# A change to a kernel

A Trainium2 kernel in Tile for eight cores. Each change is traced through the code before it is run; then its result is given, and at the end why.

## The inputs

From the reference program:

~~~python
D_MODEL = 1024
BATCH = 1
SEQ = 512
DEPTH = 2
GRID_W = 64
CTX_LEN = 256
N_MIXERS = 2
N_ATTN_LAYERS = (DEPTH + 1) // 2
N_SSM_LAYERS = DEPTH // 2
HEAD_DIM = 128
N_HEADS = D_MODEL // HEAD_DIM
N_KV_HEADS = 2
KV_REP = N_HEADS // N_KV_HEADS
Q_BLOCK = 128
ROPE_THETA = 10000.0
SSM_GROUP = 16
SSM_GROUPS = D_MODEL // SSM_GROUP
SSM_STATE = 64
STEP_MIN = 1e-3
STEP_MAX = 1e-1
D_FF = 2816
CONV_W = 3
N_MOD = 6
EPS = 1e-6
kernel_name = "hybrid_attn_s5_convffn_dit"
~~~

The reference program's inputs, by name, type and shape, before any split over the cores:

~~~text
x: bfloat16 [1, 512, 1024]
c: bfloat16 [1, 1024]
ctx: bfloat16 [1, 256, 1024]
c_ctx: bfloat16 [1024]
w_mod: bfloat16 [2, 1024, 6144]
b_mod: bfloat16 [2, 6144]
g_pre_mix: bfloat16 [2, 1024]
g_post_mix: bfloat16 [2, 1024]
g_pre_ffn: bfloat16 [2, 1024]
g_post_ffn: bfloat16 [2, 1024]
w_qkv: bfloat16 [1, 1024, 1536]
q_norm_g: bfloat16 [1, 128]
k_norm_g: bfloat16 [1, 128]
w_o: bfloat16 [1, 1024, 1024]
ssm_lambda_re: bfloat16 [1, 2, 64, 64]
ssm_lambda_im: bfloat16 [1, 2, 64, 64]
ssm_log_step: bfloat16 [1, 2, 64]
ssm_b_re: bfloat16 [1, 2, 64, 64, 16]
ssm_b_im: bfloat16 [1, 2, 64, 64, 16]
ssm_c_re: bfloat16 [1, 2, 64, 16, 64]
ssm_c_im: bfloat16 [1, 2, 64, 16, 64]
ssm_d: bfloat16 [1, 1024]
w_glu_a: bfloat16 [1, 1024, 1024]
w_glu_b: bfloat16 [1, 1024, 1024]
w_up: bfloat16 [2, 1024, 5632]
conv_w: bfloat16 [2, 3, 5632]
conv_b: bfloat16 [2, 5632]
w_down: bfloat16 [2, 2816, 1024]
~~~

## The kernel

This version passes the check below. Parts that the changes do not touch are left out, as marked.

~~~python
import math
import numpy as np
import concourse.bass as bass
from concourse import mybir
F32 = mybir.dt.float32
F16 = mybir.dt.float16
BF = mybir.dt.bfloat16
I32 = mybir.dt.int32
ACT = mybir.ActivationFunctionType
ALU = mybir.AluOpType
AX = mybir.AxisListType
GROUPS = [list(range(8))]
CORES = ("core_a", "core_b", "hbm")
EPS = 1e-6
KT = 8
NCTX, NLAT = 32, 64
FW = (128, 128, 96)
CTX, LAT = 0, 1
NS = (NCTX, NLAT)
# ... lines 20 to 34 left out
def _consts():
    f16 = np.float16
    ident = np.eye(128, dtype=f16)
# ... lines 38 to 48 left out
    ang = np.concatenate([row[:, None] * freq, col[:, None] * freq], axis=-1).T
# ... lines 50 to 54 left out
    c32 = np.concatenate([np.tile(pf[None], (64, 1)), np.tile(pb[None], (64, 1))]).astype(np.float32)
    return np.ascontiguousarray(c16), np.ascontiguousarray(c32)
class K:
    def __init__(self, tc, ins, out):
        self.tc, self.nc, self.ins, self.out = tc, tc.nc, ins, out
        self.uid = 0
        self.ut = {}
        self.pl, self.uid_mm = None, 0
        self.L = None
# ... lines 64 to 67 left out
    def table(self, name):
        self.nc.scalar.preload_act_table_set(name)
    def act(self, out, in_, func, **kw):
        return self.nc.scalar.activation(out, in_, func, **kw)
    def t(self, shape, dt, name, tag=None, pool=None, **kw):
        self.uid += 1
        pool = pool or self.sb
        return pool.tile(shape, dt, name=f"{name}_{self.uid}", tag=tag or f"{name}_{self.uid}", **kw)
    def rt(self, shape, dt, tag, pool=None):
        self.uid += 1
        return (pool or self.rot_pool).tile(shape, dt, name=f"{tag}_{self.uid}", tag=tag, bufs=2)
    def e2(self, shape, dt):
        self.uid += 1
        return self.E.tile(shape, dt, name=f"e2_{self.uid}", tag="e2", bufs=4)
    def ps(self):
        self.uid += 1
        if self.pl is not None and self.uid_mm % 7 >= 3:
            p = self.pl.tile([128, 512], F32, name=f"mx_{self.uid}", tag="mx", bufs=4)
        else:
            p = self.pp.tile([128, 512], F32, name=f"mm_{self.uid}", tag="mm", bufs=3)
        self.uid_mm += 1
        return p
    def ps2(self):
        self.uid += 1
        return self.pe.tile([128, 1024], F32, name=f"pair_{self.uid}", tag="pair", bufs=2)
    def psx(self):
# ... lines 94 to 104 stand in the diff
            i = cc.remote_dma_broadcast_einops(out, in_, remote_sem=r, **{kind: pat})
            cc.wait_inc(r, i, acquire=[out])
    def block(self, outs):
        return self.tc.collective(replica_groups=GROUPS, shared_outs=outs, sems=len(outs))
    def send(self, cc, i, out, in_, kind):
        pat = {"repeat": "R p f -> S p R f", "rearrange": "R p S f -> S p R f"}[kind]
        n = cc.remote_dma_broadcast_einops(out, in_, remote_sem=cc.sems[i], **{kind: pat})
        cc.wait_inc(cc.sems[i], n, acquire=[out])
    def warm(self, n):
        p = self.psx()
        for _ in range(n):
            self.nc.tensor.matmul(p[:], lhsT=self.ones[:], rhs=self.wtile[:], start=True, stop=True)
    def allgather(self, out, in_):
        self.coll(out, in_, "repeat", "R p f -> S p R f")
    def alltoall(self, out, in_):
        self.coll(out, in_, "rearrange", "R p S f -> S p R f")
    def evac(self, i, out, in_):
        if i % 2 == 0:
            return self.nc.vector.tensor_copy(out, in_)
        return self.act(out, in_, ACT.Identity)
    def run(self):
        tc, nc = self.tc, self.nc
        E = mybir.EngineType
        with tc.sbuf_pool(name="sb", bufs=1) as self.sb, tc.sbuf_pool(name="rot", bufs=2) as self.rot_pool, \
                tc.psum_pool(name="pp", bufs=1) as self.pp, \
# ... lines 130 to 170 stand in the diff
            for s in (CTX, LAT):
                self.ffn_end(0, s)
            self.table("silu_and_others")
            self.ssm()
            self.table("natural_log_exp_and_others")
            self.glu_end()
            self.table("silu_and_others")
            self.warm(9)
            self.drain(self.ffn_up(1, LAT))
            self.warm(8)
            self.table("natural_log_exp_and_others")
            self.ffn_down(1, LAT)
            self.ffn_end(1, LAT)
    def drain(self, g):
        for _ in g:
            pass
    def load(self, out, in_, gate=None, eng=None):
        d = (eng or self.nc.sync).dma_start(out=out, in_=in_)
        if gate is not None:
            self.sync(d, gate)
        return d
    def setup(self):
        nc, ins, t = self.nc, self.ins, self.t
# ... lines 194 to 196 left out
        self.H = H = (slice(0, 64), slice(64, 128))
        aq, gq = nc.scalar, nc.gpsimd
# ... lines 199 to 203 left out
        for i, v in enumerate((EPS, 16 * EPS, math.pi / 2)):
            nc.vector.memset(self.eps[:, i:i + 1], v)
        self.cvec = t([128, 2], BF, "cvec")
        self.load(self.cvec[:, 0:1], ins["c_ctx"].rearrange("(p f) -> p f", f=1), eng=aq)
        self.load(self.cvec[:, 1:2], ins["c"].rearrange("o (p f) -> p (o f)", f=1), eng=aq)
        wm0 = self.wm0 = t([128, 6144], BF, "wm0", tag="wm")
        self.load(wm0[:, 0:2048], ins["w_mod"][0][:, 0:2048])
        self.lst = t([128, 8], BF, "lst")
# ... lines 212 to 221 stand in the diff
        self.xo = [xo[64:96, :], xo[0:64, :]]
        for s, nm in ((LAT, "x"), (CTX, "ctx")):
            self.load(self.xo[s], ins[nm][0][bass.ds(pid * NS[s], NS[s]), :])
        self.load(self.c32[:], k32[:])
        vr1 = t([96, 128], BF, "vr1", pool=self.E)
        self.load(vr1[:], ins["b_mod"].rearrange("l (m p) -> (l m) p", p=128))
        vr2 = t([67, 128], BF, "vr2", pool=self.E)
        for j, nm in enumerate(("g_pre_mix", "g_post_mix", "g_pre_ffn", "g_post_ffn")):
            self.load(vr2[16 * j:16 * j + 16, :], ins[nm].rearrange("l (k p) -> (l k) p", p=128))
        for j, nm in enumerate(("q_norm_g", "k_norm_g", "ssm_d")):
            self.load(vr2[64 + j:65 + j, :], ins[nm][:, :])
        self.ident, self.rotm, self.perm = (self.c16[:, a:b] for a, b in ((0, 128), (128, 256), (256, 352)))
        self.rope = t([128, 1024], F16, "rope", pool=self.E)
# ... lines 235 to 237 left out
    def columns_mm(self):
        nc = self.nc
        p = self.pcol = self.ps()
        nc.tensor.matmul(p[:, 0:96], lhsT=self.vr1[:], rhs=self.ident[0:96, 0:96], start=True, stop=True)
        nc.tensor.matmul(p[:, 128:195], lhsT=self.vr2[:], rhs=self.ident[0:67, 0:67], start=True, stop=True)
    def columns_copy(self):
# ... lines 244 to 248 left out
        self.gq = t([128, 2], F32, "gq")
        nc.vector.tensor_scalar(self.gq[:, 0:1], self.gT[:, 64:65], 128 ** -0.5, None, ALU.mult)
        nc.vector.tensor_copy(self.gq[:, 1:2], self.gT[:, 65:66])
# ... lines 252 to 255 left out
    def load_qk(self, gate):
        ins, t, pid = self.ins, self.t, self.pid
        self.wqkv = t([128, KT, 3, 128], BF, "wqkv", pool=self.E)
        wq = ins["w_qkv"][0].rearrange("(k p) n -> p k n", p=128)
        kv = (pid // 4) * 128
        for i, o in ((1, kv + 1024), (0, pid * 128), (2, kv + 1280)):
            self.load(self.wqkv[:, :, i, :], wq[:, :, bass.ds(o, 128)], gate)
        H = self.H
        for i in range(2):
            for d in range(2):
                self.load(self.raw[H[d], i], ins[("ssm_b_re", "ssm_b_im")[i]][0][d].rearrange("g n c -> n g c"), gate)
                self.load(self.crow[:, i, d, :], ins[("ssm_c_re", "ssm_c_im")[i]][0][d].rearrange("g c n -> (g c) n"), gate)
    def bulk(self, gate):
        nc, ins, t, pid, H = self.nc, self.ins, self.t, self.pid, self.H
        self.load(self.rope[:], self.k16[:, 352:], gate)
        self.load(self.wm0[:, 2048:6144], ins["w_mod"][0][:, 2048:6144], gate)
        self.wo_w = t([128, 8, 1024], BF, "wo", tag="w16")
        src = ins["w_o"][0].rearrange("(k p) n -> p k n", p=128)
        for h in range(2):
            self.load(self.wo_w[:, 4 * h:4 * h + 4], src[:, 4 * h:4 * h + 4], gate)
# ... lines 276 to 282 stand in the diff
            for ft in range(3):
                o, b, w = pid * 352 + (2816 * h + 128 * ft), 24 * h + 8 * ft, FW[ft]
                self.load(vr3[b:b + 6, 0:w], ins["conv_w"].rearrange("l t f -> (l t) f")[:, bass.ds(o, w)], gate)
                self.load(vr3[b + 6:b + 8, 0:w], ins["conv_b"][:, bass.ds(o, w)], gate)
    def load_ffn(self, l, gate):
        ins, t, pid = self.ins, self.t, self.pid
        wu = t([128, KT, 2, 352], BF, "wu", tag="wu")
        src = ins["w_up"][l].rearrange("(k p) n -> p k n", p=128)
        for h in (1, 0):
            self.load(wu[:, :, h, :], src[:, :, bass.ds(pid * 352 + 2816 * h, 352)], gate)
        wd = t([128, 3, 1024], BF, "wd", tag="wd")
        self.load(wd[:, 0:2, :], ins["w_down"][l][0:256, :].rearrange("(k p) n -> p k n", p=128), gate)
        self.load(wd[0:96, 2, :], ins["w_down"][l][256:352, :], gate)
        self.wu.append(wu)
        self.wd.append(wd)
    def conv_cols(self):
        nc = self.nc
        self.cv = self.t([128, 48], F32, "cv")
        p = self.psx()
        nc.tensor.matmul(p[:, 0:48], lhsT=self.vr3[:], rhs=self.ident[0:48, 0:48], start=True, stop=True)
        nc.vector.tensor_copy(self.cv[:], p[:, 0:48])
    def entry(self):
        nc, t, H = self.nc, self.t, self.H
        V = nc.vector
        self.raw = t([128, 2, 8, 16], BF, "raw")
        self.crow = t([128, 2, 2, 64], BF, "crow")
        self.modT = t([128, 2, 2, 6, 8], F32, "modT")
        self.G, self.S, self.PM = {}, {}, {}
        self.ev = [None, None]
        self.table("silu_and_others")
        silu = self.silu = t([128, 2], F16, "silu")
        self.act(silu[:], self.cvec[:], ACT.Silu)
        self.table("natural_log_exp_and_others")
        dt = t([128, 8], F32, "dt", pool=self.E)
        W = t([128, 3, 8], F32, "ssw", pool=self.E)
        self.warm(8)
        self.mod_gemv(0, 0, 2, self.wm0)
# ... lines 320 to 343 stand in the diff
            o = (64, 0)[s]
            for k in range(KT):
# ... lines 346 to 365 stand in the diff
        with self.block([self.ev[0][:], self.ev[1][:]]) as cc:
            for s in range(2):
                n = NS[s]
                v3 = lambda a: a.rearrange("p (k n) -> p k n", n=n)
                bk = lambda a: a[:, s, :].unsqueeze(2).to_broadcast([128, KT, n])
                h = t([128, KT, n], F16, "h", tag="h%d" % s, bufs=2)
# ... lines 372 to 386 stand in the diff
        pv = p[:, 0:(m1 - m0) * 16].rearrange("p (c s) -> p c s", s=2)
        for c in range((m1 - m0) * 8):
            o = (m0 * 8 + c) * 128
            nc.tensor.matmul(pv[:, c, :], lhsT=wm[:, o:o + 128], rhs=self.silu[:], start=True, stop=True)
        self.pend = (l, m0, m1, pv)
    def mod_send(self):
        nc, t = self.nc, self.t
        l, m0, m1, pv = self.pend
        nm = m1 - m0
        mine = t([128, 2, nm * 8], F32, "modp")
        cp = nc.vector.tensor_copy(mine[:], pv.rearrange("p c s -> p s c"))
        every = t([128, 8, 2 * nm * 8], F32, "mode", tag="mode")
        self.allgather(every[:], mine[:].rearrange("p s c -> p (s c)"))
        self.pend = (l, m0, m1, every)
        return cp
    def mod_finish(self):
        nc, t = self.nc, self.t
        l, m0, m1, every = self.pend
        nm = m1 - m0
        red = t([128, 2, nm, 8], F32, "modr")
        nc.vector.reduce_sum(red[:].rearrange("p s m k -> p (s m k)"), every[:].rearrange("p r f -> p f r"), axis=AX.X)
        for s in range(2):
            nc.vector.tensor_add(self.modT[:, l, s, m0:m1, :], red[:, s], self.bT[:, l, m0:m1, :])
        if m0 <= 1 < m1:
            self.pre_vec(l, 0)
        if m0 <= 4 < m1:
            self.pre_vec(l, 1)
        for i, m in ((0, 2), (1, 5)):
            if m0 <= m < m1:
                pm = self.PM[l, i] = t([128, 2, 8], F32, "PM")
                for s in range(2):
                    nc.vector.tensor_mul(pm[:, s], self.modT[:, l, s, m, :], self.g(1 + 2 * i, l))
# ... lines 419 to 423 left out
        self.S[l, i] = self.modT[:, l, :, 3 * i, :]
    def rsqrt(self, out, in_, scale, eps=0):
        P = in_.shape[0]
# ... lines 427 to 430 left out
    def qkv(self):
# ... lines 432 to 434 left out
        def proj(s, which, p):
            n = NS[s]
            ev = self.ev[s][:].rearrange("p r (k n) -> p r k n", n=n)
            for k in range(KT):
                i = nc.tensor.matmul(p[:, 0:8 * n].rearrange("p (r n) -> p r n", n=n), lhsT=self.wqkv[:, k, which, :], rhs=ev[:, :, k, :], start=(k == 0), stop=(k == KT - 1))
            return i
# ... lines 441 to 462 left out
        def norm(p, which, rb, N):
            qn = t([128, N], F16, "qn", pool=self.E)
            nc.vector.scalar_tensor_tensor(qn[:], p, self.gq[:, which:which + 1], rb, ALU.mult, ALU.mult)
            return qn
        def rope(qn):
            p3 = self.ps()
            nc.tensor.matmul(p3[:], lhsT=self.rotm, rhs=qn[:], start=True, stop=True)
            a = self.rt([128, 512], F16, "ra", self.E)
            b = self.rt([128, 512], F16, "rbb", self.E)
            nc.vector.tensor_mul(a[:], qn[:], self.cos)
            nc.vector.tensor_mul(b[:], p3[:], self.sin)
            q = t([128, 512], F16, "qr", pool=self.E)
            nc.vector.tensor_add(q[:], a[:], b[:])
            return q
        def diag(m):
            nc.vector.reciprocal(m[:, 2:3], m[:, 1:2])
            dg = self.rt([128, 128], F16, "dgp", self.E)
            nc.vector.tensor_scalar(dg[:], self.ident, m[:, 2:3], None, ALU.mult)
            return dg
        def soften(pr, m, p):
            self.act(pr, p, ACT.Exp, bias=m[:, 0:1], accum_out=m[:, 1:2])
# ... lines 484 to 490 stand in the diff
        rc = stat(sc)
# ... lines 492 to 501 stand in the diff
        cs = [slice(256 * i, 256 * i + 256) for i in range(2)]
        prc = t([128, 512], F16, "prc", pool=self.E)
        for i in range(2):
            nc.tensor.matmul(psc[:, cs[i]], lhsT=self.qT[CTX][:, 128 * i:128 * i + 128], rhs=self.kT[CTX][:], start=True, stop=True)
        proj(LAT, 0, pl[1][:, 0:512])
        for i in range(2):
            nc.vector.tensor_reduce(mc[i][:, 0:1], psc[:, cs[i]], axis=AX.X, op=ALU.max, negate=True)
        rk = stat(sk)
        sq = square(pl[1][:, 0:512])
        for i in range(2):
            soften(prc[:, cs[i]], mc[i], psc[:, cs[i]])
        kn = norm(pl[0][:, 0:512], 1, rk[:], 512)
        rq = stat(sq)
        self.kT[LAT] = rope(kn)
        dc = [diag(m) for m in mc]
        values(LAT)
        qn = norm(pl[1][:, 0:512], 0, rq[:], 512)
        self.qT[LAT] = rope(qn)
        p = self.ps()
        for i in range(4):
            nc.tensor.matmul(p[:, 128 * i:128 * i + 128], lhsT=prc[:, 128 * i:128 * i + 128], rhs=dc[i // 2][:], start=True, stop=True)
        pTc = t([128, 4, 128], F16, "pTc", pool=self.E)
        self.act(pTc[:].rearrange("p a b -> p (a b)"), p[:], ACT.Identity)
        turn_values(2, 6)
        ms, prs, pts, sp = {}, {}, {}, {}
        def scores(i):
            q = self.qT[LAT][:, 128 * i:128 * i + 128]
            p = sp[i] = self.ps2()
            nc.tensor.matmul(p[:, 256:512], lhsT=q, rhs=self.kT[CTX][:], start=True, stop=True)
            nc.tensor.matmul(p[:, 512:1024], lhsT=q, rhs=self.kT[LAT][:], start=True, stop=True)
# ... lines 532 to 539 stand in the diff
        def mix_ctx():
            p = self.psx()
            for i in range(2):
                for kt in range(2):
# ... lines 544 to 585 stand in the diff
        p = self.ps()
        for m in range(8):
            for k in range(KT):
                self.wo_last = nc.tensor.matmul(p[:, m * n:(m + 1) * n], lhsT=self.wo_w[:, k, 128 * m:128 * m + 128], rhs=self.orecv[s][:, k, :], start=(k == 0), stop=(k == KT - 1))
        self.pwo[s] = p[:, 0:8 * n]
    def stat(self, sq, n, eps=0):
        nc = self.nc
        p = self.ps()
        for k in range(KT):
            nc.tensor.matmul(p[:, 0:n], lhsT=self.ones[:], rhs=sq[:, k * n:(k + 1) * n], start=(k == 0), stop=(k == KT - 1))
        rb = self.rt([128, n], BF, "rstd%d" % n)
        self.rsqrt(rb[:], p[:, 0:n], 1.0 / 1024, eps)
        return rb
    def boundary(self, s, z, PM, G, S, eps):
        nc, t = self.nc, self.t
        n = NS[s]
        v3 = lambda a: a.rearrange("p (k n) -> p k n", n=n)
        bk = lambda a: a[:, s, :].unsqueeze(2).to_broadcast([128, KT, n])
        bt = lambda a: a.unsqueeze(1).to_broadcast([128, KT, n])
        sq = self.rt([128, KT * n], BF, "bsq%d" % n)
        self.act(sq[:], z, ACT.Square)
        zm = self.rt([128, KT * n], BF, "zm%d" % n)
        nc.vector.tensor_tensor(v3(zm[:]), v3(z), bk(PM), ALU.mult)
        rb = self.stat(sq, n, eps)
        nc.vector.tensor_tensor(v3(zm[:]), v3(zm[:]), bt(rb[:]), ALU.mult)
        xn = t([128, KT * n], F32, "xn", tag="x%d" % s, bufs=2)
        nc.vector.tensor_add(xn[:], self.x[s][:], zm[:])
        self.x[s] = xn
        sq2 = self.rt([128, KT * n], BF, "bsq%d" % n)
        self.act(sq2[:], xn[:], ACT.Square)
        yield 1
        xg = self.rt([128, KT * n], BF, "zm%d" % n)
        nc.vector.tensor_tensor(v3(xg[:]), v3(xn[:]), bk(G), ALU.mult)
        rb2 = self.stat(sq2, n)
        nc.vector.tensor_tensor(v3(xg[:]), v3(xg[:]), bt(rb2[:]), ALU.mult)
        self.h = t([128, KT, n], F16, "h", tag="h%d" % s, bufs=2)
        nc.vector.tensor_tensor(self.h[:], v3(xg[:]), bk(S), ALU.add)
    def gather_h(self, s):
        n = NS[s]
        ev = self.t([128, 8, KT * n], F16, "ev", tag="ev%d" % s)
        self.allgather(ev[:], self.h[:].rearrange("p k n -> p (k n)"))
        self.ev[s] = ev
    def ffn_up(self, l, s):
        nc, t = self.nc, self.t
        n = NS[s]
        N = 8 * n
        ev = self.ev[s][:].rearrange("p r (k n) -> p r k n", n=n)
        ut = self.ut[s] = t([128, 3, N], BF, "ut", tag="ut%d" % s)
        todo = []
        def gate(ft, ys):
# ... lines 636 to 639 left out
        for ft in range(3):
            w = FW[ft]
            ys = []
            for h in (1, 0):
                p = self.ps()
                for k in range(KT):
                    mm = nc.tensor.matmul(p[0:w, 0:N].rearrange("p (r n) -> p r n", n=n), lhsT=self.wu[l][:, k, h, 128 * ft:128 * ft + w], rhs=ev[:, :, k, :], start=(k == 0), stop=(k == KT - 1))
# ... lines 647 to 660 left out
    def late_loads(self, gate):
        ins, t = self.ins, self.t
        self.wg = []
        for nm in ("w_glu_b", "w_glu_a"):
# ... lines 665 to 669 left out
    def ffn_down(self, l, s):
        nc, t = self.nc, self.t
        n = NS[s]
        N = 8 * n
        rec = [t([128, 8, 4 * n], BF, "dr", tag="dr%d" % s, bufs=2, pool=self.L) for _ in range(2)]
        with self.block([rec[0][:], rec[1][:]]) as cc:
            for half in range(2):
                send = t([128, 8, 4, n], BF, "ds", tag="ds", bufs=2, pool=self.L)
                for mm in range(4):
                    m = 4 * half + mm
                    p = self.ps()
                    for ft in range(3):
                        w = FW[ft]
                        nc.tensor.matmul(p[:, 0:N], lhsT=self.wd[l][0:w, ft, 128 * m:128 * m + 128], rhs=self.ut[s][0:w, ft, :], start=(ft == 0), stop=(ft == 2))
                    self.evac(mm, send[:, :, mm, :], p[:, 0:N].rearrange("p (r n) -> p r n", n=n))
                self.send(cc, half, rec[half][:], send[:].rearrange("p r m n -> p r (m n)"), "rearrange")
        if l == 0 and s == CTX:
            self.rec = {}
        self.rec[s] = rec
    def ffn_end(self, l, s):
# ... lines 690 to 695 left out
        if l == 0:
            if s == CTX:
                self.u = []
            self.drain(self.boundary(s, p[:, 0:8 * n], self.PM[0, 1], self.G[1, 0], self.S[1, 0], 0))
            u = t([128, 8, n], F16, "u", pool=self.L)
            self.alltoall(u[:], self.h[:])
            self.u.append(u)
# ... lines 703 to 705 left out
        sq = self.rt([128, KT * n], BF, "bsq%d" % n)
        self.act(sq[:], z, ACT.Square)
        zm = self.rt([128, KT * n], BF, "zm%d" % n)
        nc.vector.tensor_tensor(v3(zm[:]), v3(z), self.PM[1, 1][:, s, :].unsqueeze(2).to_broadcast([128, KT, n]), ALU.mult)
        rb = self.stat(sq, n)
        xb = self.rt([128, KT * n], BF, "bsq%d" % n)
        allx = [t([64, 8, 512], BF, "allx", tag=tg) for tg in ("w16", "wm")]
        out = self.out[0].rearrange("(r t) d -> t r d", r=8)
        with self.block([a[:] for a in allx]) as cc:
            for half in range(2):
                h = slice(256 * half, 256 * half + 256)
                nc.vector.tensor_tensor(v3(zm[:, h]), v3(zm[:, h]), rb[:].unsqueeze(1).to_broadcast([128, 4, n]), ALU.mult)
                nc.vector.tensor_add(xb[:, h], self.x[s][:, h], zm[:, h])
                p = self.ps()
                for k in range(4):
                    kk = 4 * half + k
                    nc.tensor.matmul(p[0:64, 128 * k:128 * k + 128], lhsT=xb[:, kk * n:(kk + 1) * n], rhs=self.ident, start=True, stop=True)
                fin = self.rt([64, 512], BF, "sl")
                self.evac(1, fin[:], p[0:64, :])
# ... lines 725 to 839 stand in the diff
        nc, t, H = self.nc, self.t, self.H
        V = nc.vector
        uc, ul = (u[:].rearrange("p a b -> p (a b)") for u in self.u)
        U = self.U
        e = 0
        for u, q in ((uc, slice(0, 16)), (ul, slice(32, 64))):
            u3 = u.rearrange("p (q j) -> p q j", j=16)
            for jb in range(4):
                p = self.ps()
                for jj in range(4):
                    last = nc.tensor.matmul(p[q, 128 * jj:128 * jj + 128], lhsT=u3[:, :, 4 * jb + jj], rhs=self.ident, start=True, stop=True)
                self.evac(e, U[q, :, 4 * jb:4 * jb + 4, :].rearrange("p g j c -> p j g c"), p[q].rearrange("p (j g c) -> p j g c", g=8, c=16))
                e += 1
        self.load_ffn(1, last)
        ub = t([128, 8, 2, 96], F16, "ub", tag="dr1", bufs=2, pool=self.L)
        for gb in range(4):
            p = self.ps()
# ... lines 857 to 860 left out
            self.evac(gb, ub[:, 2 * gb:2 * gb + 2].rearrange("p a b c -> p (a b c)"), p[:, 0:384])
        Y = t([32, 16, 8, 16], BF, "Y", tag="ds", bufs=2, pool=self.L)
        St = t([128, 2, 8, 32], F16, "St", pool=self.L)
# ... lines 864 to 873 left out
        po = [self.ps() for _ in range(4)]
# ... lines 875 to 880 left out
        def scan(b):
            gs = slice(4 * b, 4 * b + 4)
# ... lines 883 to 891 left out
        def turned(b):
            gs = slice(4 * b, 4 * b + 4)
# ... lines 894 to 898 left out
        def states(b, ha, hb):
            gs = slice(4 * b, 4 * b + 4)
# ... lines 901 to 919 left out
        py = self.ps()
# ... lines 921 to 924 left out
        gs = self.rt([128, 8, 64], BF, "bsq64")
# ... lines 926 to 948 left out
    def glu_end(self):
        self.drain(self.boundary(LAT, self.z2[:], self.PM[1, 0], self.G[1, 1], self.S[1, 1], 1))
# ... lines 951 to 953 left out
~~~

## The check

Each version is built for the chip and then run in the instruction-level simulator with its race detector on. The run must end, and the outputs must be finite and agree with the reference within bounds. A version can fail by a data race, a semaphore race, a deadlock, NaN or inf, wrong values, a read of memory that it has not written, or a refusal by the build. The simulator fills memory that was never written with NaN and refuses most reads of bytes that still belong to an earlier tile. Tile gives a tile its slot at its first write; tiles of one tag take their slots in the order in which the code first writes them, while other ready work may be reordered; a deadlock over slots is found when the kernel is built.

## Change 1, to the kernel above

~~~diff
--- before.py
+++ after.py
@@ -94,11 +94,7 @@
         self.uid += 1
         return self.pp.tile([128, 512], F32, name=f"pre_{self.uid}", tag="pre", bufs=1)
     def psk(self):
-        return self.psx() if self.pl is None else self.ps()
-    def fill(self, n):
-        for _ in range(n):
-            if next(self.gen, None) is None:
-                break
+        return self.ps()
     def coll(self, out, in_, kind, pat):
         with self.tc.collective(replica_groups=GROUPS, shared_outs=[out], sems=1) as cc:
             (r,) = cc.sems
@@ -130,41 +126,52 @@
                 tc.manual_schedule(engines={E.PE, E.DVE, E.Activation, E.SP, E.Pool}):
           with tc.sbuf_pool(name="early", bufs=1) as self.E, tc.psum_pool(name="pe", bufs=1) as self.pe:
             self.setup()
-            self.gen = self.ssm_gen()
             self.entry()
             self.qkv()
+            V, P = nc.vector, nc.gpsimd
+            self.products(P, (2,))
+            self.weights_sum(1)
+            for b in range(2):
+                for r in range(2):
+                    self.turn_weights(b, r)
             next(self.bc)
-            self.fill(3)
-            self.warm(6)
+            self.warm(3)
             self.wo(LAT)
             self.drain(self.bc)
             self.gather_h(CTX)
             bl = self.boundary(LAT, self.pwo[LAT], self.PM[0, 0], self.G[0, 1], self.S[0, 1], 0)
             next(bl)
-            self.fill(2)
+            self.products(V, (3,), (0,))
+            for g in range(4):
+                self.kernel(g)
             self.drain(bl)
             self.gather_h(LAT)
-            self.fill(2)
             self.table("silu_and_others")
           with tc.sbuf_pool(name="late", bufs=1, reuse_waits="tile") as self.L, \
                   tc.psum_pool(name="pl", bufs=1, reuse_waits="tile") as self.pl:
             up = self.ffn_up(0, CTX)
-            next(up)
-            self.fill(1)
             self.drain(up)
             self.mod_gemv(1, 0, 6, self.wm1)
             self.mod_send()
-            self.fill(6)
+            self.products(V, (3,), (1,))
+            self.weights_sum(2)
+            for r in range(2):
+                self.turn_weights(2, r)
             up = self.ffn_up(0, LAT)
             next(up)
             self.ffn_down(0, CTX)
             next(up)
-            self.fill(2)
             self.drain(up)
             self.table("natural_log_exp_and_others")
-            self.fill(200)
+            self.products(V, (3,), (2, 3))
+            self.weights_sum(3)
+            self.scan_coefficients()
+            self.ffn_down(0, LAT)
+            for r in range(2):
+                self.turn_weights(3, r)
+            for g in range(4, 8):
+                self.kernel(g)
             self.toeplitz()
-            self.ffn_down(0, LAT)
             self.mod_finish()
             self.U = self.t([64, 8, 16, 16], F16, "U", tag="ds", bufs=2, pool=self.L)
             nc.vector.memset(self.U[:], 0.0)
@@ -212,10 +219,10 @@
         self.lam = t([128, 2, 8], BF, "lam")
         self.c32 = t([128, n32.shape[1]], F32, "c32", pool=self.E)
         for d in range(2):
+            for i, nm in enumerate(("ssm_lambda_im", "ssm_lambda_re")):
+                self.load(self.lam[H[d], 1 - i, :], ins[nm][0][d].rearrange("g n -> n g"), eng=gq)
+        for d in range(2):
             self.load(self.lst[H[d], :], ins["ssm_log_step"][0][d:d + 1, :].to_broadcast([64, 8]), eng=gq)
-        for i, nm in enumerate(("ssm_lambda_re", "ssm_lambda_im")):
-            for d in range(2):
-                self.load(self.lam[H[d], i, :], ins[nm][0][d].rearrange("g n -> n g"), eng=gq)
         self.c16 = t([128, 352], F16, "c16")
         self.load(self.c16[:], k16[:, 0:352])
         xo = t([96, 1024], BF, "xo", pool=self.E)
@@ -276,7 +283,6 @@
         self.wu, self.wd = [], []
         self.load_ffn(0, gate)
         self.wm1 = self.t([128, 6144], BF, "wm1", tag="wm")
-        self.load(self.wm1[:], self.ins["w_mod"][1], gate)
         self.vr3 = vr3 = t([48, 128], BF, "vr3", pool=self.E)
         nc.vector.memset(vr3[:], 0.0)
         for h in range(2):
@@ -320,24 +326,11 @@
         g = self.mod_send()
         self.load_qk(g)
         self.act(dt[:], self.lst[:], ACT.Exp)
-        P = nc.gpsimd
-        P.tensor_mul(W[:, 0], self.lam[:, 0], dt[:])
-        P.tensor_mul(W[:, 1], self.lam[:, 1], dt[:])
+        V.tensor_mul(W[:, 0], self.lam[:, 0], dt[:])
+        V.tensor_mul(W[:, 1], self.lam[:, 1], dt[:])
         self.reduce_angle(W[:, 1], W[:, 1], 8)
-        P.tensor_scalar(W[:, 2], W[:, 1], 16.0, None, ALU.mult)
-        self.reduce_angle(W[:, 2], W[:, 2], 8)
-        b = lambda i, w: W[:, i].unsqueeze(2).to_broadcast([128, 8, w])
-        c = lambda a, w: self.c32[:, a:a + w].unsqueeze(1).to_broadcast([128, 8, w])
-        mag = self.mag = t([128, 8, 34], F32, "mag")
-        P.tensor_tensor(mag[:], b(0, 34), c(0, 34), ALU.mult)
-        ang = self.ang = t([128, 2, 8, 82], F32, "ang")
-        P.tensor_tensor(ang[:, 0, :, 0:34], b(1, 34), c(0, 34), ALU.mult)
-        P.tensor_tensor(ang[:, 0, :, 34:82], b(2, 48), c(34, 48), ALU.mult)
-        f0, f1 = (ang[:, i].rearrange("p b c -> p (b c)") for i in range(2))
-        self.reduce_angle(f0, f0, 656)
-        self.S_rot, self.C_rot = ang[:, 0, :, 34:82], ang[:, 1, :, 34:82]
-        rbs, xr = [], []
-        px = []
+        self.reduce_angle(W[:, 2], W[:, 1], 8, 16.0)
+        rbs, xr, px = [], [], []
         for s in range(2):
             n = NS[s]
             p = self.ps()
@@ -346,20 +339,32 @@
                 nc.tensor.matmul(p[:, k * n:(k + 1) * n], lhsT=self.xo[s][:, 128 * k:128 * k + 128], rhs=self.ident[o:o + n, o:o + n], start=True, stop=True)
             px.append(p)
         self.columns_mm()
-        self.x = [t([128, KT * n], F32, "x0", tag="x%d" % s, bufs=2) for s, n in enumerate(NS)]
         sqs = [self.rt([128, KT * n], BF, "bsq%d" % n) for n in NS]
         for s in range(2):
-            w, w1 = KT * NS[s], KT * NS[1 - s]
-            self.act(sqs[s][:], px[s][:, 0:w], ACT.Square)
-            V.tensor_copy(self.x[1 - s][:], px[1 - s][:, 0:w1])
+            self.act(sqs[s][:], px[s][:, 0:KT * NS[s]], ACT.Square)
         for s in range(2):
             rbs.append(self.stat(sqs[s], NS[s]))
+        b = lambda i, w: W[:, i].unsqueeze(2).to_broadcast([128, 8, w])
+        c = lambda a, w: self.c32[:, a:a + w].unsqueeze(1).to_broadcast([128, 8, w])
+        mag = self.mag = t([128, 8, 34], F32, "mag")
+        ang = self.ang = t([128, 2, 8, 82], F32, "ang")
+        f0, f1 = (ang[:, i].rearrange("p b c -> p (b c)") for i in range(2))
+        V.tensor_tensor(mag[:], b(0, 34), c(0, 34), ALU.mult)
+        V.tensor_tensor(ang[:, 0, :, 0:34], b(1, 34), c(0, 34), ALU.mult)
+        V.tensor_tensor(ang[:, 0, :, 34:82], b(2, 48), c(34, 48), ALU.mult)
+        self.S_rot, self.C_rot = ang[:, 0, :, 34:82], ang[:, 1, :, 34:82]
         self.columns_copy()
         for s in range(2):
             n = NS[s]
             a = self.rt([128, KT * n], F16, "zm%d" % n)
-            V.tensor_tensor(a[:].rearrange("p (k n) -> p k n", n=n), self.x[s][:].rearrange("p (k n) -> p k n", n=n), rbs[s][:].unsqueeze(1).to_broadcast([128, KT, n]), ALU.mult)
+            V.tensor_tensor(a[:].rearrange("p (k n) -> p k n", n=n), px[s][:, 0:KT * n].rearrange("p (k n) -> p k n", n=n), rbs[s][:].unsqueeze(1).to_broadcast([128, KT, n]), ALU.mult)
             xr.append(a)
+        self.reduce_angle(f0, f0, 656)
+        self.x = [t([128, KT * n], F32, "x0", tag="x%d" % s, bufs=2) for s, n in enumerate(NS)]
+        self.act(mag[:], mag[:], ACT.Exp)
+        self.table("silu_and_others")
+        for s in range(2):
+            self.act(self.x[s][:], px[s][:, 0:KT * NS[s]], ACT.Identity)
         self.mod_finish()
         G, S = self.G[0, 0], self.S[0, 0]
         self.ev = [t([128, 8, KT * n], F16, "ev", tag="ev%d" % s) for s, n in enumerate(NS)]
@@ -372,15 +377,14 @@
                 V.tensor_tensor(v3(xr[s][:]), v3(xr[s][:]), bk(G), ALU.mult)
                 V.tensor_tensor(h[:], v3(xr[s][:]), bk(S), ALU.add)
                 self.send(cc, s, self.ev[s][:], h[:].rearrange("p k n -> p (k n)"), "repeat")
-        self.act(mag[:], mag[:], ACT.Exp)
+        inside = 1.0 - 4e-7
         self.act(f1, f0, ACT.Abs)
-        self.table("silu_and_others")
-        inside = 1.0 - 4e-7
         self.act(f0, f0, ACT.Sin, scale=inside)
         self.act(f1, f1, ACT.Sin, scale=-inside, bias=self.eps[:, 2:3])
+        self.output_matrix()
         self.table("natural_log_exp_and_others")
-        self.warm(18)
-        self.fill(6)
+        self.warm(8)
+        self.pole_powers()
     def mod_gemv(self, l, m0, m1, wm):
         nc = self.nc
         p = self.psx()
@@ -484,7 +488,7 @@
         send = [t([128, 8, n], BF, "os", pool=self.E) for n in NS]
         self.orecv = [t([128, 8, n], BF, "or") for n in NS]
         pc = self.ps()
-        proj(CTX, 1, pc[:, 0:256])
+        self.bulk(proj(CTX, 1, pc[:, 0:256]))
         proj(CTX, 0, pc[:, 256:512])
         sc = square(pc[:, 0:512])
         values(CTX)
@@ -492,10 +496,10 @@
         self.kT[CTX] = norm(pc[:, 0:256], 1, rc[:, 0:256], 256)
         self.qT[CTX] = norm(pc[:, 256:512], 0, rc[:, 256:512], 256)
         turn_values(0, 2)
-        self.warm(4)
+        self.input_matrix()
+        self.products(nc.gpsimd, (0,))
         pl = [self.ps2(), self.ps2()]
-        first = proj(LAT, 1, pl[0][:, 0:512])
-        self.bulk(first)
+        proj(LAT, 1, pl[0][:, 0:512])
         sk = square(pl[0][:, 0:512])
         psc = self.psx()
         mc = [self.rt([128, 3], F32, "mx", self.E) for _ in range(2)]
@@ -532,8 +536,7 @@
         def peak(i):
             m = ms[i] = self.rt([128, 3], F32, "mx", self.E)
             nc.vector.tensor_reduce(m[:, 0:1], sp[i][:, 256:1024], axis=AX.X, op=ALU.max, negate=True)
-        def turn(i):
-            dg = diag(ms[i])
+        def turn(i, dg):
             pts[i] = [self.ps(), self.ps()]
             for j in range(6):
                 nc.tensor.matmul(pts[i][j // 3][:, 128 * (j % 3):128 * (j % 3) + 128], lhsT=prs[i][:, 128 * j:128 * j + 128], rhs=dg[:], start=True, stop=True)
@@ -544,42 +547,53 @@
                     nc.tensor.matmul(p[:, 128 * i:128 * i + 128], lhsT=self.v[:, kt, :], rhs=pTc[:, 2 * i + kt, :], start=(kt == 0), stop=(kt == 1))
             self.act(send[CTX][:].rearrange("p a b -> p (a b)"), p[:, 0:256], ACT.Identity)
             self.alltoall(self.orecv[CTX][:], send[CTX][:])
+        def copy_out(i, j):
+            if i not in pTs:
+                pTs[i] = self.rt([128, 6, 128], F16, "pT", self.E)
+            self.evac(j, pTs[i][:, 3 * j:3 * j + 3, :].rearrange("p a b -> p (a b)"), pts[i][j][:, 0:384])
         def mix(i):
-            pT = self.rt([128, 6, 128], F16, "pT", self.E)
-            for j in range(2):
-                self.evac(j, pT[:, 3 * j:3 * j + 3, :].rearrange("p a b -> p (a b)"), pts[i][j][:, 0:384])
-            p = self.psx()
+            p = po[i] = self.psx()
             for kt in range(6):
-                nc.tensor.matmul(p[:, 0:128], lhsT=self.v[:, kt, :], rhs=pT[:, kt, :], start=(kt == 0), stop=(kt == 5))
-            return p
-        def leave(i, p):
-            self.act(send[LAT][:, 2 * i:2 * i + 2, :].rearrange("p a b -> p (a b)"), p[:, 0:128], ACT.Identity)
+                nc.tensor.matmul(p[:, 0:128], lhsT=self.v[:, kt, :], rhs=pTs[i][:, kt, :], start=(kt == 0), stop=(kt == 5))
+        def leave(i):
+            self.act(send[LAT][:, 2 * i:2 * i + 2, :].rearrange("p a b -> p (a b)"), po[i][:, 0:128], ACT.Identity)
+        pTs, po = {}, {}
         scores(0)
+        scores(1)
         peak(0)
         mix_ctx()
         self.mod_gemv(0, 2, 6, self.wm0)
-        self.mod_send()
+        cp = self.mod_send()
+        self.load(self.wm1[:], self.ins["w_mod"][1], cp)
+        self.products(nc.gpsimd, (1,))
         for i in range(6):
-            if i < 3:
-                scores(i + 1)
             if i < 4:
                 pr = prs[i] = self.rt([128, 768], F16, "pr", self.E)
                 soften(pr[:], ms[i], sp[i][:, 256:1024])
+            if 1 <= i < 5:
+                copy_out(i - 1, 1)
+            if i >= 2:
+                leave(i - 2)
             if i < 3:
                 peak(i + 1)
+            if i < 4:
+                dg = diag(ms[i])
             if 1 <= i < 5:
-                p = mix(i - 1)
+                copy_out(i - 1, 0)
+            if i < 2:
+                scores(i + 2)
             if i < 4:
-                turn(i)
+                turn(i, dg)
             if 1 <= i < 5:
-                leave(i - 1, p)
+                mix(i - 1)
             if i == 3:
-                self.mod_finish()
-                self.pwo = [None, None]
-                self.wo(CTX)
-                self.bc = self.boundary(CTX, self.pwo[CTX], self.PM[0, 0], self.G[0, 1], self.S[0, 1], 0)
+                self.weights_sum(0)
         self.alltoall(self.orecv[LAT][:], send[LAT][:])
+        self.mod_finish()
+        self.pwo = [None, None]
+        self.wo(CTX)
         self.conv_cols()
+        self.bc = self.boundary(CTX, self.pwo[CTX], self.PM[0, 0], self.G[0, 1], self.S[0, 1], 0)
     def wo(self, s):
         nc = self.nc
         n = NS[s]
@@ -725,115 +739,104 @@
                 self.send(cc, half, allx[half][:], fin[:], "repeat")
         for half in range(2):
             nc.sync.dma_start(out=out[:, :, 512 * half:512 * half + 512], in_=allx[half][:])
-    def reduce_angle(self, out, in_, w):
-        P = self.nc.gpsimd
+    def reduce_angle(self, out, in_, w, m=1.0):
+        V = self.nc.vector
         k = self.t([128, w], F32, "pk", pool=self.E)[:]
-        P.tensor_scalar(k, in_, 1.0 / (2 * math.pi), 12582912.0, ALU.mult, ALU.add)
-        P.tensor_scalar(k, k, 12582912.0, 2 * math.pi, ALU.subtract, ALU.mult)
-        P.tensor_tensor(out, in_, k, ALU.subtract)
-    def ssm_gen(self):
+        V.tensor_scalar(k, in_, m / (2 * math.pi), 12582912.0, ALU.mult, ALU.add)
+        V.tensor_scalar(k, k, 12582912.0, 2 * math.pi, ALU.subtract, ALU.mult)
+        V.scalar_tensor_tensor(out, in_, m, k, ALU.mult, ALU.subtract)
+    def pole_powers(self):
         nc, t, H = self.nc, self.t, self.H
         V = nc.vector
-        PW = t([128, 2, 8, 34], F32, "PW")
-        pr, pi = PW[:, 0], PW[:, 1]
-        V.tensor_mul(pr, self.mag[:], self.ang[:, 1, :, 0:34])
-        V.tensor_mul(pi, self.mag[:], self.ang[:, 0, :, 0:34])
-        pes = []
-        for b in range(4):
-            pe = t([128, 2, 34, 16], F16, "pe", tag="pe", bufs=4)
-            nc.gpsimd.tensor_copy(pe[:], PW[:, 0, 2 * b:2 * b + 2, :].unsqueeze(3).to_broadcast([128, 2, 34, 16]))
-            pes.append(pe)
-        yield 1
-        f = t([128, 8, 8], F32, "ff")
+        PW = self.PW = t([128, 2, 8, 34], F32, "PW")
+        V.tensor_mul(PW[:, 0], self.mag[:], self.ang[:, 1, :, 0:34])
+        V.tensor_mul(PW[:, 1], self.mag[:], self.ang[:, 0, :, 0:34])
+        f = self.f = t([128, 8, 8], F32, "ff")
         a_re, a_im, den, nr, fr, fi, t1, t2 = (f[:, i] for i in range(8))
         for d in range(2):
             V.tensor_copy(f[H[d], 0:2], PW[H[d], :, :, (1, 16)[d]])
         lre, lim = self.lam[:, 0], self.lam[:, 1]
         V.tensor_mul(t1, lre, lre)
         V.tensor_mul(t2, lim, lim)
+        V.tensor_scalar(nr, a_re, -1.0, None, ALU.add)
         V.tensor_add(den, t1, t2)
+        V.tensor_mul(t1, nr, lre)
         V.reciprocal(den, den)
-        V.tensor_scalar(nr, a_re, -1.0, None, ALU.add)
-        yield 1
-        V.tensor_mul(t1, nr, lre)
         V.tensor_mul(t2, a_im, lim)
+        V.tensor_mul(fi, a_im, lre)
         V.tensor_add(fr, t1, t2)
+        V.tensor_mul(t1, nr, lim)
         V.tensor_mul(fr, fr, den)
-        V.tensor_mul(t1, a_im, lre)
-        V.tensor_mul(t2, nr, lim)
-        V.tensor_sub(fi, t1, t2)
+        V.tensor_sub(fi, fi, t1)
         V.tensor_mul(fi, fi, den)
-        yield 1
-        raw = self.raw
+    def input_matrix(self):
+        t, raw, H = self.t, self.raw, self.H
+        V = self.nc.vector
         bx = self.rt([128, 2, 2, 8, 16], F32, "y0")
-        BX = t([128, 2, 2, 8, 16], F16, "BX")
-        for i, ff in enumerate((fr, fi)):
+        BX = self.BX = t([128, 2, 2, 8, 16], F16, "BX")
+        for i in range(2):
             for r in range(2):
-                V.tensor_tensor(bx[:, i, r], raw[:, r], ff.unsqueeze(2).to_broadcast([128, 8, 16]), ALU.mult)
+                V.tensor_tensor(bx[:, i, r], raw[:, r], self.f[:, 4 + i].unsqueeze(2).to_broadcast([128, 8, 16]), ALU.mult)
         V.tensor_sub(BX[:, 0, 0], bx[:, 0, 0], bx[:, 1, 1])
         V.tensor_add(BX[:, 0, 1], bx[:, 0, 1], bx[:, 1, 0])
         V.tensor_copy(BX[:, 1, 1], BX[:, 0, 0])
         V.tensor_scalar(BX[:, 1, 0], BX[:, 0, 1], -1.0, None, ALU.mult)
-        CX = t([128, 2, 2, 8, 16], F16, "CX")
+        BZ = self.BZ = t([128, 2, 2, 8, 16], F16, "BZ")
+        V.memset(BZ[:], 0.0)
+        for d in range(2):
+            V.tensor_copy(BZ[H[d], d], BX[H[d], 0])
+    def output_matrix(self):
+        nc = self.nc
+        CX = self.CX = self.t([128, 2, 2, 8, 16], F16, "CX")
         p = self.psx()
         for r in range(2):
             nc.tensor.matmul(p[:, 128 * r:128 * r + 128], lhsT=self.crow[:, r].rearrange("p a b -> p (a b)"), rhs=self.ident, start=True, stop=True)
         for (i, r), q, sg in (((0, 0), 0, 1.0), ((0, 1), 1, -1.0), ((1, 0), 1, -1.0), ((1, 1), 0, -1.0)):
             self.act(CX[:, i, r].rearrange("p a b -> p (a b)"), p[:, 128 * q:128 * q + 128], ACT.Identity, scale=sg)
-        yield 1
-        BZ = t([128, 2, 2, 8, 16], F16, "BZ")
-        V.memset(BZ[:], 0.0)
-        for d in range(2):
-            V.tensor_copy(BZ[H[d], d], BX[H[d], 0])
-        Kall = self.Kall = t([16, 8, 496], F16, "Kall")
-        Wc = self.Wc = t([128, 2, 8, 18, 16], F16, "Wc")
-        WT = self.WT = t([128, 2, 8, 2, 128], F16, "WT")
-        def products(b, X, r, a, n):
+        self.Kall = self.t([16, 8, 496], F16, "Kall")
+        self.Wc = self.t([128, 2, 8, 18, 16], F16, "Wc")
+        self.WT = self.t([128, 2, 8, 2, 128], F16, "WT")
+        self.q = {}
+    def products(self, eng, chunks, which=range(4)):
+        for b in chunks:
             gs = slice(2 * b, 2 * b + 2)
-            q = [self.rt([128, 2, 18, 16], F16, "q%d" % i) for i in range(2)]
-            xb = lambda i: X[:, i, r][:, gs, :].unsqueeze(2).to_broadcast([128, 2, n, 16])
-            nc.gpsimd.tensor_tensor(q[1][:, :, 0:n], xb(1), PW[:, 1, gs, a:a + n].unsqueeze(3).to_broadcast([128, 2, n, 16]), ALU.mult)
-            V.tensor_tensor(q[0][:, :, 0:n], xb(0), pes[b][:, :, a:a + n, :], ALU.mult)
-            return q
-        def transposed(b, r, q):
-            p = self.psk()
-            for g in range(2):
-                for h in range(2):
-                    for i in range(2):
-                        nc.tensor.matmul(p[:, 128 * (2 * g + h):128 * (2 * g + h) + 128], lhsT=q[i][:, g, 8 * h:8 * h + 8, :].rearrange("p a b -> p (a b)"), rhs=self.ident, start=(i == 0), stop=(i == 1))
-            self.act(WT[:, r, 2 * b:2 * b + 2].rearrange("p a b c -> p (a b c)"), p[:], ACT.Identity)
-        for b in range(4):
-            gs = slice(2 * b, 2 * b + 2)
-            q = products(b, CX, 0, 0, 18)
-            yield 1
-            V.tensor_tensor(Wc[:, 0, gs], q[0][:], q[1][:], ALU.add)
-            q = products(b, CX, 1, 0, 18)
-            yield 1
-            V.tensor_tensor(Wc[:, 1, gs], q[0][:], q[1][:], ALU.add)
-            q0 = products(b, BX, 0, 18, 16)
-            yield 1
-            q1 = products(b, BX, 1, 18, 16)
-            transposed(b, 0, q0)
-            yield 1
-            transposed(b, 1, q1)
-            yield 1
-            for g in range(2 * b - 2, 2 * b + 2) if b % 2 else ():
-                p = self.psk()
-                for lo, hi, terms in ((0, 240, ((1, 32),)), (240, 256, ((1, 272), (0, 0))), (256, 496, ((0, 16),))):
-                    mm = [(d, o, r) for d, o in terms for r in range(2)]
-                    for i, (d, o, r) in enumerate(mm):
-                        nc.tensor.matmul(p[0:16, lo:hi], lhsT=BZ[:, d, r, g, :], rhs=Wc[:, r, g].rearrange("p a b -> p (a b)")[:, o:o + hi - lo], start=(i == 0), stop=(i == len(mm) - 1))
-                self.act(Kall[:, g, :], p[0:16, 0:496], ACT.Identity)
-                yield 1
-        D0 = self.D0 = t([128, 2, 2, 4, 48], F32, "D0")
+            for w in which:
+                X, r = (self.CX, self.BX)[w // 2], w % 2
+                a, n = ((0, 18), (18, 16))[w // 2]
+                self.q[b, w] = []
+                for i in range(2):
+                    q = self.t([128, 2, 18, 16], F16, "q", tag="q", bufs=16)
+                    eng.tensor_tensor(q[:, :, 0:n], X[:, i, r][:, gs, :].unsqueeze(2).to_broadcast([128, 2, n, 16]), self.PW[:, i, gs, a:a + n].unsqueeze(3).to_broadcast([128, 2, n, 16]), ALU.mult)
+                    self.q[b, w].append(q)
+    def weights_sum(self, b):
+        for r in range(2):
+            q = self.q[b, r]
+            self.nc.vector.tensor_tensor(self.Wc[:, r, 2 * b:2 * b + 2], q[0][:], q[1][:], ALU.add)
+    def turn_weights(self, b, r):
+        p = self.psk()
+        q = self.q[b, 2 + r]
+        for g in range(2):
+            for h in range(2):
+                for i in range(2):
+                    self.nc.tensor.matmul(p[:, 128 * (2 * g + h):128 * (2 * g + h) + 128], lhsT=q[i][:, g, 8 * h:8 * h + 8, :].rearrange("p a b -> p (a b)"), rhs=self.ident, start=(i == 0), stop=(i == 1))
+        self.act(self.WT[:, r, 2 * b:2 * b + 2].rearrange("p a b c -> p (a b c)"), p[:], ACT.Identity)
+    def kernel(self, g):
+        p = self.psk()
+        for lo, hi, terms in ((0, 240, ((1, 32),)), (240, 256, ((1, 272), (0, 0))), (256, 496, ((0, 16),))):
+            mm = [(d, o, r) for d, o in terms for r in range(2)]
+            for i, (d, o, r) in enumerate(mm):
+                self.nc.tensor.matmul(p[0:16, lo:hi], lhsT=self.BZ[:, d, r, g, :], rhs=self.Wc[:, r, g].rearrange("p a b -> p (a b)")[:, o:o + hi - lo], start=(i == 0), stop=(i == len(mm) - 1))
+        self.act(self.Kall[:, g, :], p[0:16, 0:496], ACT.Identity)
+    def scan_coefficients(self):
+        V, H = self.nc.vector, self.H
+        D0 = self.D0 = self.t([128, 2, 2, 4, 48], F32, "D0")
         for d, i in ((0, 16), (1, 1)):
             for r in range(2):
                 for b in range(2):
                     V.tensor_copy(D0[H[d], b, r], self.mag[H[d], 4 * b:4 * b + 4, i:i + 1].to_broadcast([64, 4, 48]))
         V.memset(D0[:].rearrange("p a b c d -> p (a b c) d")[:, :, 0:1], 0.0)
-        yield 1
     def toeplitz(self):
-        M = self.M = self.t([128, 2, 8, 256], F16, "M", pool=self.L)
+        M = self.M = self.t([128, 8, 512], F16, "ev", tag="ev1")[:].rearrange("p a (b c) -> p (a b c)", b=2).rearrange("p (h g c) -> p h g c", h=2, g=8)
         for j in range(16):
             self.load(M[(j % 8) * 16:(j % 8) * 16 + 16, j // 8], self.Kall[:, :, (15 - j) * 16:(15 - j) * 16 + 256])
     def ssm(self):
~~~

### Trace

1. Hunks in the diff's order.
   - `psk` becomes `ps()`; `fill` is removed.
   - `run`: the generator `self.gen` is replaced by direct calls; `toeplitz` now follows `ffn_down(0, LAT)`.
   - `setup`: the `lam` loads move ahead of the `lst` loads.
   - `bulk`: the `wm1` load leaves.
   - `entry`: angle work moves from Pool to DVE; `x` is copied after the stats; the PSUM tiles `px` (tag "mm", 3 slots) live longer; Exp moves.
   - `qkv`: the gate of `bulk` moves to the CTX projection; the loop over `i` is repipelined (tags "pT", "mx", "pre", "pair", "mm"); `wm1` is loaded on gate `cp`.
   - SSM weights: `products`, `weights_sum`, `turn_weights`, `kernel`; tag "q" with 16 slots replaces q0/q1; `pe` disappears.
   - `toeplitz`: `M` moves to tag "ev1" in the main pool, through two `rearrange` calls.

2. `psk` and `fill`. Callers of `psk` are `turn_weights` and `kernel`. Each matmul output ends at column 512 or 496 of a [128, 512] fp32 tile, which is one 2 KiB bank. Every printed call of `fill` has gone with its definition, and `self.gen` has no printed reader left.

3. `setup`. For i = 0 the name is lambda_im and the index 1 - i = 1; for i = 1 it is lambda_re at index 0. `lam[:, 0]` is still the real part. Only the order on one queue changes.

4. `reduce_angle(W[:, 2], W[:, 1], 8, 16.0)`. k = round(16x/2π)·2π, then out = 16x - k. Formerly 16x was written first and reduced in place, so the value is equal. The operands are SBUF tiles on VectorE, which is legal. For `f0` the input and output coincide exactly and m = 1.0.

5. `entry`, PSUM slots. Can the stats get a bank? `px[0]`, `px[1]` and `pcol` fill the three "mm" slots, because `self.pl` is None there. `stat(sqs[0])` needs a fourth, while `px[0]` is held until the product with `rbs[0]` and the Identity copy. The product needs that very stat. `pcol`, however, is freed by `columns_copy`, whose DVE predecessors are `mag` and `ang`; these need no stat. Tile allocates from a free pool, so stat 0 can take the bank of `pcol`, and stat 1 takes it after the rsqrt of stat 0. The body of `columns_copy` is partly left out, so the bank's full release there is not printed. No cycle follows from the printed lines.

6. `entry`, names. `output_matrix` creates `CX`, `Kall`, `Wc`, `WT` and `q`. It reads `crow`, loaded by `load_qk(g)` earlier in code order. `pole_powers` comes after the two Sin activations and reads `mag` after its Exp. `self.f` rows 4 and 5 are fr and fi; `input_matrix` uses `4 + i`. The expression fi = (a_im·lre - nr·lim)·den is the old one. `nr` is written before `V.tensor_mul(t1, nr, lre)`.

7. Tag "q", 16 slots. `products(gpsimd, (0,))` fills 8 and chunk 1 fills 16. Chunk 2 then needs 8 slots. Four come from `weights_sum(0)` at i == 3, and four from `weights_sum(1)` or `turn_weights(0, ·)`, both of which stand later in code. Does Pool waiting there close a cycle? PE's `turn_weights(0, r)` needs only q of chunk 0, and DVE's `weights_sum(1)` only q of chunk 1, both written. Neither waits for chunk 2. Chunk 3, w = 0 takes slots already freed by `weights_sum(1)`, `turn_weights(0, ·)` or `turn_weights(1, ·)`. Later `products(V, (3,), (2, 3))` follows `turn_weights(2, ·)`. At the last trip every chunk has been consumed. No cycle.

8. `kernel(0..3)` reads `Wc` groups 0 to 3, written by `weights_sum(0)` and `(1)`. `kernel(4..7)` follows `weights_sum(2)` and `(3)`. The transposes read `q[:, :, 0:16]`, the bytes written with n = 16. `weights_sum` reads all 18, written with n = 18.

9. The loop in `qkv`. i = 0: soften(0), peak(1), diag(0), scores(2), turn(0). i = 1: copy_out(0, 1), soften(1), peak(2), diag(1), copy_out(0, 0), scores(3), turn(1), mix(0). `peak(2)` reuses the "mx" slot of `ms[0]`, whose last reader is diag(0). `mix(1)` at i = 2 takes the single "pre" bank after `leave(0)` in the same trip. i = 5 does only leave(3). `scores(2)` takes a "pair" after soften(0) and peak(0). All four heads' LAT blocks leave before the `alltoall`.

10. `wm1`. Its first write is now gated on `cp`, the copy after the last `wm0` matmuls. The "wm" slot passes in code order, and `mod_gemv(1, 0, 6, self.wm1)` reads it long after.

11. `toeplitz`. The tile is `self.t([128, 8, 512], F16, "ev", tag="ev1")`, with 8192 bytes per partition, the same shape as the LAT `ev`. Its slot would pass from the `gather_h(LAT)` tile after `ffn_up(0, LAT)`, which is drained earlier in code. The view is next:
   `[:].rearrange("p a (b c) -> p a (b c)", b=2).rearrange("p (h g c) -> p h g c", h=2, g=8)`.
   The first call splits 512 into b = 2, c = 256 and joins them again on the right side, still as a separate axis from a. Its result has shape [128, 8, 512], three axes.

12. Does the second call accept that? Its left side `p (h g c)` names two axes: p and one composite of 2·8·256 = 4096. The operand has three axes: 128, 8, 512. A flat second axis of 4096 would need `p (a b c)` on the right of the first call, and the printed text keeps `p a`. Every other printed use of `rearrange` matches one left group to each axis, for instance `"p a b -> p (a b)"`. If the composite were matched to axis a alone, 8 would not be divisible by h·g = 16 either. So no reading of the pattern gives [128, 2, 8, 256].

13. This line runs while the kernel is being traced, once, unconditionally, from `self.toeplitz()` in `run`. It precedes scheduling, slot allocation and simulation, so neither a race nor a slot question from step 5 can appear first.

14. Weighing. Steps 2 to 10 found no certain fault; the tightest is the bank for the stats, closed by the release of `pcol`. Step 12 is certain on every schedule: a two-axis pattern is applied to a three-axis access pattern. The forecast is that construction stops with a shape or pattern error in `toeplitz`.

Verdict before the run: the build refuses it (chance of passing: 8 in 100).

### Result

The version passed the check.

## Why change 1 passed

A near version was refused by the build:

~~~text
ValueError: Not enough space for pool "late" with 53.5 kb per partition, max_allocated=0 in MemoryType.SB. There was 49.6875 kb per partition left
Pool allocated at kernel.py:182
~~~

From that version to this one:

~~~diff
--- before.py
+++ after.py
@@ -837,5 +837,5 @@
         V.memset(D0[:].rearrange("p a b c d -> p (a b c) d")[:, :, 0:1], 0.0)
     def toeplitz(self):
-        M = self.M = self.t([128, 2, 8, 256], F16, "M", pool=self.L)
+        M = self.M = self.t([128, 8, 512], F16, "ev", tag="ev1")[:].rearrange("p a (b c) -> p (a b c)", b=2).rearrange("p (h g c) -> p h g c", h=2, g=8)
         for j in range(16):
             self.load(M[(j % 8) * 16:(j % 8) * 16 + 16, j // 8], self.Kall[:, :, (15 - j) * 16:(15 - j) * 16 + 256])
~~~

The tightest place is the home of `M`. In the near version `toeplitz` took `self.t([128, 2, 8, 256], F16, "M", pool=self.L)`: 2·8·256·2 = 8192 bytes, 8 KiB per partition of its own. The build refused pool "late": 53.5 KiB wanted, 49.6875 left, 3.8125 KiB short. Without `M` the pool wants 45.5 KiB, which fits with 4.1875 KiB over. That sum is from the message and the shape.

The passing version instead writes `tag="ev1"` in the main pool. The LAT `ev` is `[128, 8, KT * n]` F16 with n = 64, also 8192 bytes, so the slot is as large as before and nothing grows. The rule is the language's: tiles of one tag share slots.

Sharing is safe because the last printed reader of that `ev` is `ffn_up(0, LAT)`, drained before `self.toeplitz()`; the loads into `M` therefore take the slot after those matmuls. The view, as the near diff prints it, flattens `p a (b c) -> p (a b c)` to 4096 elements, then splits them as h = 2, g = 8, c = 256.

Tag "q" holds too: chunk 2 reuses slots freed by `weights_sum(0)` and then by `weights_sum(1)` or `turn_weights(0, r)`, none of which needs chunk 2.

On a chip. No chip run of this version is shown, and a pass in the simulator leaves that open.

The trace in hindsight. Steps 11 and 12 went wrong. Step 11 quoted the first `rearrange` as ending in `p a (b c)`. The line that ran, as the near diff prints it, ends in `p (a b c)`. That leaves two axes, 128 and 4096, and `"p (h g c) -> p h g c"` with h = 2, g = 8 fits them: 4096 = 2·8·256.

Step 12 built a certain refusal on the quoted pattern. A first call that changes nothing, followed by one that needs a flat axis, was a sign that the text should be checked again; the byte match of 8·512 and 2·8·256 shows what the line is for. Step 13 is right about when the line runs, but the refusal that it and the last step expect falls with it.

Step 11 counted 8192 bytes correctly but did not ask why `M` left `self.L`; the "late" pool's space was never weighed. Steps 5 and 7 reached sound results: `pcol` frees a bank for the stats, and the 16 "q" slots close no cycle. Step 9 has two slips that change no result: in each trip the code calls `soften(i)` before `copy_out(i - 1, 1)`, not after it, and the four LAT blocks are four query blocks of the core's one head, not four heads.

To carry over. When a tile moves to a tag of another pool, check that its bytes fit in the tag's slot, that the old tile's last reader comes earlier in code, and work the reshape through axis by axis from the exact text.
